# A change to a kernel

A Trainium2 kernel in raw Bass. Each change is traced through the code before it is run; then its result is given, and at the end why.

## The inputs

From the reference program:

~~~python
D_MODEL = 1024
BATCH = 1
SEQ = 256
DEPTH = 1
MEM_LEN = 256
HEAD_DIM = 64
MIX_WIDTH = D_MODEL
DA_WIDTH = MIX_WIDTH // 2
SB_WIDTH = MIX_WIDTH - DA_WIDTH
DA_HEADS = DA_WIDTH // (2 * HEAD_DIM)
DA_V = 2 * HEAD_DIM
SB_HEADS = SB_WIDTH // HEAD_DIM
DA_Q_COLS = DA_HEADS * 2 * HEAD_DIM
DA_K_COLS = DA_HEADS * 2 * HEAD_DIM
DA_V_COLS = DA_HEADS * DA_V
SB_COLS = SB_HEADS * HEAD_DIM
IN_COLS = DA_Q_COLS + DA_K_COLS + DA_V_COLS + 3 * SB_COLS
ROT_DIM = HEAD_DIM // 4
ROPE_THETA = 500000.0
X_HEADS = 4
X_HEAD_DIM = D_MODEL // X_HEADS
D_FF = 4 * D_MODEL
Q_BLOCK = 128
EPS = 1e-6
ROPE_THETA_2 = 10000.0
NORM_EPS = 1e-6
NEG = -1e30
NSA_HEADS = 12
NSA_KV_GROUPS = 3
NSA_HPG = NSA_HEADS // NSA_KV_GROUPS
CMP_BLOCK = 32
CMP_STRIDE = 16
CMP_HIDDEN = 256
SLC_BLOCK = 64
SLC_TOPK = 16
WIN_SIZE = 512
SLC_Q_BLOCK = 64
WIN_Q_BLOCK = 128
DIL_PAIRS = ((128, 1), (512, 4), (2048, 16))
DIL_GROUPS = len(DIL_PAIRS)
DIL_HPG = 4
DIL_HEADS = DIL_GROUPS * DIL_HPG
def setup_inputs(seed=0):
    out = dict(first_inputs(seed))
    for name, value in second_inputs(seed + 1).items():
        if name != "x":
            out[name + "_2"] = value
    return out
def setup_inputs(seed=0):
    import zlib
    import numpy as np
    out = dict(_drawn_inputs(seed))
    spreads = {}
    factors = {'lambda_k1': 3.127,
     'lambda_q2': 3.306,
     'g_subln': 4.834,
     'g_cross': 8.0,
     'g_mem': 8.0,
     'g_mlp': 3.211,
     'norm1_g_2': 7.557,
     'q_norm_a_2': 8.0,
     'k_norm_cmp_2': 8.0,
     'k_norm_slc_2': 8.0,
     'k_norm_win_2': 8.0,
     'cmp_k_pos_2': 5.913,
     'q_norm_b_2': 8.0,
     'k_norm_b_2': 8.0,
     'norm2_g_2': 8.825,
     'cmp_v_pos_2': 6.064}
    for name, (base, spread) in spreads.items():
        noise = np.random.default_rng([zlib.crc32(name.encode()), seed]).standard_normal(out[name].shape)
        drawn = base * np.exp(spread * noise) if base else spread * noise
        out[name] = __import__('jax').numpy.asarray(drawn.astype(out[name].dtype))
    for name, factor in factors.items():
        out[name] = (out[name] * factor).astype(out[name].dtype)
    return out
~~~

## The kernel

This version passes the check below. Parts that the changes do not touch are left out, as marked.

~~~python
import math
from contextlib import ExitStack
import numpy as np
import concourse.bass as bass
from concourse import mybir
D = 1024
S = 256
P = 128
NT = S // P
KT = D // P
HD = 64
EPS = 1e-6
# ... lines 13 to 29 left out
def constants():
# ... lines 31 to 51 left out
    for g, (win, dil) in enumerate(DIL):
# ... lines 53 to 58 left out
def build(nc, a, out):
# ... lines 60 to 62 left out
    with ctx:
        def sb(name, shape, dt=f32):
            return ctx.enter_context(nc.sbuf_tensor(name, shape, dt))
        def sem(name):
            return ctx.enter_context(nc.semaphore(name))
        RAW = [sb(f"raw{i}", [P, 2048]) for i in range(3)]
        HI = [sb(f"w_hi{i}", [P, 4096], f32r) for i in range(2)]
        LO = [sb(f"w_lo{i}", [P, 4096], f32r) for i in range(2)]
        XH = [sb(f"x_hi{i}", [P, 2048], f32r) for i in range(2)]
# ... lines 72 to 79 left out
        AR = sb("arena", [P, 16712])
# ... lines 81 to 88 left out
        def bank(b, n=1):
            return PS[:, 512 * b:512 * (b + n)]
# ... lines 91 to 96 left out
        u_qa, u_ka, u_va, u_vs = (AR[:, 1024 * i:1024 * i + 1024].rearrange("p (t c) -> p t c", t=NT)
# ... lines 98 to 102 left out
        xT, memT = AR[:, 5120:7168], AR[:, 12288:14336]
# ... lines 104 to 132 left out
        rstd_n = small(14)
        r45 = rstd_n[:, 10:12]
# ... lines 135 to 139 left out
        lams = small(2)
        lame = small(2)
# ... lines 142 to 173 left out
        msk_loaded, misc_loaded = sem("msk_loaded"), sem("misc_loaded")
        gain_loaded = [sem(f"gain_loaded{i}") for i in range(7)]
        out_stored = sem("out_stored")
# ... lines 177 to 183 stand in the diff
        w1_loaded = sem("w1_loaded")
        raw_used = sem("raw_used")
        idle_ready = sem("idle_ready")
# ... lines 187 to 200 left out
        lam_arg, lam_exp = sem("lam_arg"), sem("lam_exp")
# ... lines 202 to 238 left out
        strips, halves = [], []
        def col_strip(w, c0, width, mode, x):
            src = w[0].rearrange("(k p) n -> p k n", p=P)
            strips.append(dict(mode=mode, w=width, x=x))
            for q in range(2):
                halves.append((src[:, 4 * q:4 * q + 4, c0:c0 + width], 4 * width, len(strips) - 1))
        def row_strip(parts, x, k0, first=False, last=False, mode="acc"):
            strips.append(dict(mode=mode, w=D, x=x, k0=k0, first=first, last=last))
            for w, r0 in parts:
                src = w[0, r0:r0 + 2 * P, :].rearrange("(k p) n -> p k n", p=P)
                halves.append((src, 2048, len(strips) - 1))
# ... lines 250 to 261 left out
        for c, mode in enumerate(("tok", "tok", "tok", "T", "T", "tok")):
# ... lines 263 to 273 left out
        IN2 = len(strips)
        for c in range(9):
            if c == 5:
                RAW_W1 = len(halves)
                halves.append((a["cmp_k_w1_2"][0].rearrange("(k p) n -> p k n", p=P)[:, 0:8, :], 2048, None))
# ... lines 279 to 282 left out
        row_strip([(a["w_o_a_2"], 512), (a["w_o_b_2"], 0)], 0, 4, False, True, "mixed")
        for c in range(2):
            row_strip([(a["w_out_2"], 512 * c), (a["w_out_2"], 512 * c + 256)], 1, 4 * c, c == 0, c == 1)
# ... lines 286 to 295 stand in the diff
                    (u2[:, 1, 2560:4096].rearrange("p (k n) -> p k n", n=256), "cmp_v_w1_2", 6, 6),
                    (AR[:, 16200:16712].rearrange("p (k n) -> p k n", n=256), "cmp_v_w1_2", 12, 2),
                    (xn[:, 1, 512:1024].rearrange("p (k n) -> p k n", n=256), "cmp_v_w1_2", 14, 2)]
        half_of = {}
        for n, (_, _, s) in enumerate(halves):
# ... lines 301 to 310 stand in the diff
                continue
            else:
                banks = [0, 1, 2, 3]
            d["need_evac"] = max(pair_user[b] for b in banks)
            if d["mode"] in ("tok", "T") or d["last"]:
                evacs += 1
                d["evac"] = evacs
                for b in banks:
                    pair_user[b] = evacs
        HALVED = [s for s, d in enumerate(strips) if s and not d.get("last")]
# ... lines 321 to 325 left out
        BANKED = [s for s, d in enumerate(strips) if d.get("last")]
# ... lines 327 to 337 left out
        for t, hs in [(0, (0, 1)), (0, (2, 3)), (1, (0,)), (1, (1,)), (1, (2,)), (1, (3,))]:
            w = P * (t + 1)
            segs = []
            for c in range(2):
                for hh in hs:
                    r = slice(64 * c, 64 * c + 64)
                    segs.append(dict(
                        row=64 * c, qk=[(qaT[r, 256 * hh + P * t:256 * hh + P * t + P], kaT[r, 256 * hh:256 * hh + w])],
                        v=[u_va[:, k, P * hh:P * hh + P] for k in range(t + 1)], vw=P))
            units.append(dict(kind="diff", t=t, hs=hs, w=w, segs=segs, pr=pr1, mask=(w - P, maskb(C_CAUS, P))))
        U_X = len(units)
        for hh in range(4):
            qk = [[(qxT[:, 256 * k + P * t:256 * k + P * t + P], kmT[:, 256 * k:256 * k + 256])
                   for k in (2 * hh, 2 * hh + 1)] for t in range(NT)]
            units.append(dict(kind="cross", hs=(hh,), w=256, segs=[dict(qk=x) for x in qk], pr=pr1))
        U_A = len(units)
        for t in range(NT):
            w = P * (t + 1)
            n = 4 if t == 0 else 2
            for u in range(12 // n):
                hs = tuple(range(n * u, n * u + n, 2)) + tuple(range(n * u + 1, n * u + n, 2))
                segs = []
                for hh in hs:
                    r = slice(64 * (hh % 2), 64 * (hh % 2) + 64)
                    g = hh // 4
                    segs.append(dict(
                        row=r.start, qk=[(qbT[r, 256 * (hh // 2) + P * t:256 * (hh // 2) + P * t + P],
                             kbT[r, 256 * (hh // 2):256 * (hh // 2) + w])],
                        v=[u2[:, k, VB + 64 * hh:VB + 64 * hh + 64] for k in range(t + 1)], vw=64))
# ... lines 367 to 369 left out
        for t in range(NT):
            w = P * (t + 1)
            for u, branches in [(u, (0, 1)) for u in range(6)] if t == 0 else [(u, (b,)) for u in range(6) for b in range(2)]:
                hs = (2 * u, 2 * u + 1)
                segs = []
                for hh in hs:
                    r = slice(64 * (hh % 2), 64 * (hh % 2) + 64)
                    g = hh // 4
                    for b in branches:
                        vcol, kc = (VS, VW)[b], 768 * b + 256 * g
                        segs.append(dict(
                            row=r.start, qk=[(qT[r, 256 * (hh // 2) + P * t:256 * (hh // 2) + P * t + P], kT[r, kc:kc + w])],
# ... lines 382 to 400 left out
        def ya_cols(x, t):
            return x[0][:, 0:1024].rearrange("p (k u) -> p k u", u=S)[:, :, P * t:P * t + P]
# ... lines 403 to 419 left out
        def raw_wait(eng, n):
            eng.wait_ge(raw_loaded[n % 3], 16 * (n // 3 + 1))
# ... lines 422 to 424 left out
        def _(sp):
            sp.dma_start(gT, a["gT"]).then_inc(gT_loaded, 16)
            sp.dma_start(xT[:, 0:1024], a["xT"][:, 0:1024]).then_inc(xT_loaded[0], 16)
            misc = []
            for n, name in enumerate(("lambda_q1", "lambda_q2", "lambda_k1", "lambda_k2")):
                misc.append((lamv[:, 64 * n:64 * n + 64], a[name][0].partition_broadcast(P)))
            misc.append((gsub, a["g_subln"][0].rearrange("(p o) -> p o", o=1)))
            for n, name in enumerate(("q_norm_a_2", "k_norm_slc_2", "k_norm_win_2", "q_norm_b_2",
                                      "k_norm_b_2", "k_norm_cmp_2")):
                misc.append((gq[:, 64 * n:64 * n + 64], a[name][0].partition_broadcast(P)))
            for n, name in enumerate(("cmp_k_pos_2", "cmp_v_pos_2")):
                misc.append((vecs[16 * n:16 * n + 16, :], a[name][0].rearrange("(t q) d -> t (q d)", q=2)))
            for n, name in enumerate(("cmp_k_w2_2", "cmp_v_w2_2")):
# ... lines 438 to 441 left out
            for n, (src, size, s) in enumerate(halves):
                if n in W1_AT:
                    sp.wait_ge(norm_used, 4)
                    sp.wait_ge(tb_done, 16)
                    for dst, kv, k0, nk in W1_PARTS[2 * W1_AT.index(n):2 * W1_AT.index(n) + 2]:
                        src1 = a[kv][0].rearrange("(k p) n -> p k n", p=P)[:, k0:k0 + nk, :]
                        sp.dma_start(dst, src1).then_inc(w1_loaded, 16)
                if n in gains_at:
                    g = gains_at[n]
                    sp.wait_ge(norm_used, g - 1)
                    if g == 6:
# ... lines 453 to 476 stand in the diff
                            sp.dma_start(small_dst, small_src).then_inc(rope_loaded, 16)
                if n == 6:
                    sp.dma_start(memT, a["memT"]).then_inc(memT_loaded, 16)
                if n == 7:
                    sp.dma_start(memx, a["mem"].rearrange("o (t p) d -> p (o t) d", p=P)).then_inc(mem_loaded, 16)
                if n == 8:
                    sp.dma_start(msk, a["cst"][:, C_SMALL:C_ALL]).then_inc(msk_loaded, 16)
                with nc.allow_non_contiguous_dma(reason="one factor per partition"):
                    for small_dst, small_src in misc[6 * (n - 9):6 * (n - 8)] if 9 <= n <= 10 else []:
                        sp.dma_start(small_dst, small_src).then_inc(misc_loaded, 16)
            for b in range(4):
                t, c = b % 2, slice(512 * (b // 2), 512 * (b // 2) + 512)
                sp.wait_ge(res_done, b + 1)
                sp.dma_start(out[0, P * t:P * t + P, c], h[:, t, c]).then_inc(out_stored, 16)
            sp.wait_ge(out_stored, 64)
        @block.gpsimd
        def _(pool):
# ... lines 494 to 513 left out
            for s in range(NS):
# ... lines 515 to 517 left out
                if s == IN2 + 13:
                    pool.wait_ge(dl_weights, 1)
                    for t in range(NT):
# ... lines 521 to 525 left out
                        G.tensor_tensor(u2[:, t, 512:768], u2[:, t, 512:768], u2[:, t, 768:1024],
                                        ALU.add).then_inc(pool_step, 1)
                        pool.wait_ge(pool_step, 2 * t + 2)
# ... lines 529 to 539 stand in the diff
                            x = nc.gpsimd.tensor_tensor(LO[s % 2][:, 2048 * q + d0:2048 * q + d1], RAW[n % 3][:, d0:d1],
                                                        HI[s % 2][:, 2048 * q + d0:2048 * q + d1].bitcast(f32),
                                                        ALU.subtract)
                        if i == len(parts) - 1:
                            x.then_inc(lo_done, 1)
        @block.scalar
        def _(act):
# ... lines 547 to 551 left out
            def norm_stats(i, src):
# ... lines 553 to 558 left out
                nc.scalar.activation(y0_n[:, c], nr_n[:, c], ACT.Exp, scale=-0.5).then_inc(norm_sq, 1)
            strip_n = [0]
            def hi(s, part=None):
                assert s == strip_n[0]
                strip_n[0] += part != 0
                for q, n in enumerate(half_of[s]):
                    if part is not None and q != part:
# ... lines 566 to 573 stand in the diff
            fill = [0]
            def fill_hi(b0=0, b1=4):
                buf, done = FILLS[fill[0]]
                act.wait_ge(strip_done, done)
                for b in range(b0, b1):
                    t, kh = b % 2, b // 2
                    act.wait_ge(tb_done, tb[0] + 1)
                    dst = XH[buf][:, 1024 * kh:1024 * kh + 1024].rearrange("p (k u) -> p k u", u=S)
                    src = bank(tb_at(tb[0])).rearrange("p (k u) -> p k u", u=P)
                    nc.scalar.activation(dst[:, :, P * t:P * t + P], src, ACT.Copy).then_inc(tb_hi, 1)
# ... lines 584 to 594 left out
            def exps(n):
# ... lines 596 to 602 left out
                for i in range(last + 1):
                    c = slice(u["w"] * i, u["w"] * i + u["w"])
                    x = nc.scalar.activation(u["pr"][n % 2][:, c], sc[:, i // per, i % per, :], ACT.Exp,
# ... lines 606 to 610 left out
            nc.scalar.activation(lame[:, 0:1], eps, ACT.Copy)
            def split(buf, src, k0):
                for k in range(k0, k0 + 4):
                    c = slice(S * k, S * k + S)
                    nc.scalar.activation(XH[buf][:, c], src[:, c], ACT.Copy,
                                         scale=gT[:, KT * buf + k:KT * buf + k + 1]).then_inc(split_hi, 1)
# ... lines 617 to 646 stand in the diff
            hi(6)
            hi(7)
            for n in range(U_X):
# ... lines 650 to 652 left out
            def sb_to_hi(half):
                act.wait_ge(z_pv, 2 * half + 2)
                nc.scalar.activation(sb_cols(XH, half), bank(2), ACT.Copy).then_inc(sb_hi, 1)
            def ya_to_hi(t):
                act.wait_ge(ya_done, t + 1)
                nc.scalar.activation(ya_cols(XH, t), ya_tile, ACT.Copy, scale=gsub).then_inc(ya_hi, 1)
            hi(9)
            for half in range(2):
# ... lines 661 to 670 left out
                for j in js:
                    link(nc.scalar.activation(sbz[j % 2], sbz[j % 2], ACT.Exp, scale=-1.0))
# ... lines 673 to 677 left out
                if half == 0:
                    for j in js:
                        act.wait_ge(z_sp, j + 1)
                        nc.scalar.activation(XH[0][:, 768 * j:768 * j + 768], sbz[j], ACT.Copy).then_inc(z_hi, 1)
                    nc.scalar.activation(y0_s, y0_s, ACT.Exp, scale=-0.5).then_inc(sub_y0, 1)
                else:
                    ya_to_hi(1)
                for j in js:
# ... lines 686 to 688 left out
                    nc.scalar.activation(wide(sba[j % 2]), z_bank(j), ACT.Exp).then_inc(z_at, 1)
# ... lines 690 to 696 left out
            def cross_exps(n):
                act.wait_ge(mx_done, n + 1)
                act.wait_ge(tr_done, n - 1)
                for t in range(NT):
                    x = nc.scalar.activation(pr1[n % 2][:, 256 * t:256 * t + 256], cross_scores(n)[:, t, :], ACT.Exp,
# ... lines 702 to 704 left out
            def cross_scale(n):
                act.wait_ge(xden_done, n - U_X + 1)
                for t in range(NT):
                    p = pr1[n % 2][:, 256 * t:256 * t + 256]
                    x = nc.scalar.activation(p, p, ACT.Copy, scale=den[:, 4 * n + t:4 * n + t + 1])
                x.then_inc(xscale_done, 1)
            def cross_hi(n):
                act.wait_ge(pv_done, n + 1)
                nc.scalar.activation(cross_out(XH, n), bank(7), ACT.Copy).then_inc(xo_hi, 1)
# ... lines 714 to 732 left out
            def mlp(base, a0, abuf, before):
                for i in range(2, 16):
                    hi(base + i)
                    for j in range(8):
                        if up_strip(0, j) == i - 2:
# ... lines 738 to 740 left out
                            nc.scalar.activation(XH[abuf][:, c], act_q, ACT.Copy).then_inc(a_hi, 1)
# ... lines 742 to 755 left out
            nc.scalar.activation(lams[:, 0:1], ss_n[:, 11:12], ACT.Copy).then_inc(norm_sq, 1)
            act.wait_ge(hg_var, 2)
            link(nc.scalar.activation(nr_n[:, 8:12], t_nr1[:, 0:4], ACT.Ln))
            nc.scalar.activation(y0_n[:, 8:12], nr_n[:, 8:12], ACT.Exp, scale=-0.5).then_inc(norm_sq, 1)
# ... lines 760 to 762 left out
            for t in range(NT):
                nc.scalar.activation(h[:, t, :], hg[:, t, :], ACT.Copy,
                                     scale=rstd_n[:, 8 + t:9 + t]).then_inc(h_scaled, 1)
# ... lines 766 to 771 left out
            def head_roots(i, heads, n=1):
# ... lines 773 to 775 left out
                nc.scalar.activation(y0_h[:, 0:m], y0_h[:, 0:m], ACT.Exp, scale=-0.5).then_inc(hn_y0, n)
            hi(IN2 + 3, 1)
            act.wait_ge(evac_done, strips[IN2 + 1]["evac"])
# ... lines 779 to 781 left out
            act.wait_ge(evac_done, strips[IN2 + 3]["evac"])
# ... lines 783 to 797 left out
            nc.scalar.activation(y0_h[0:15, 0:3], y0_h[0:15, 0:3], ACT.Exp, scale=-0.5).then_inc(kc_y0, 1)
            hi(IN2 + 7)
            act.wait_ge(evac_done, strips[IN2 + 5]["evac"])
# ... lines 801 to 804 left out
            nc.scalar.activation(scb[:, :], scb[:, :], ACT.Exp).then_inc(cs_exp, 1)
            hi(IN2 + 9)
            act.wait_ge(evac_done, strips[IN2 + 6]["evac"])
# ... lines 808 to 811 left out
            for n in range(U_A, NU):
# ... lines 813 to 820 left out
                if n == U_N + 4:
                    act.wait_ge(dl_arg, 1)
                    nc.scalar.activation(dl[1], dl[1], ACT.Exp).then_inc(dl_exp, 1)
# ... lines 824 to 835 left out
        def _(dve):
# ... lines 837 to 879 left out
            def split_x(buf, src, k0=0, k1=KT):
                for k in range(k0, k1):
                    c = slice(S * k, S * k + S)
                    dve.wait_ge(split_hi, KT * buf + k + 1)
                    V.scalar_tensor_tensor(XL[buf][:, c], src[:, c], gT[:, KT * buf + k:KT * buf + k + 1],
                                           XH[buf][:, c].bitcast(f32), ALU.mult, ALU.subtract).then_inc(split_lo, 1)
            def fill_lo_block(b):
# ... lines 887 to 891 left out
                dst = XL[buf][:, c].rearrange("p (k u) -> p k u", u=S)[:, :, P * t:P * t + P]
                sub = XH[buf][:, c].bitcast(f32).rearrange("p (k u) -> p k u", u=S)[:, :, P * t:P * t + P]
                src = bank(tb_at(tb[0])).rearrange("p (k u) -> p k u", u=P)
                V.tensor_tensor(dst, src, sub, ALU.subtract).then_inc(tb_evac, 1)
# ... lines 896 to 905 left out
            def evac(s, dst, scale=None, rows=None, rb=False, rB=rB):
                d = strips[s]
                dve.wait_ge(strip_done, s + 1)
                src = bank(d["pair"], 2)
                if d["mode"] == "tok":
                    src = src.rearrange("p (t c) -> p t c", t=NT)[:, :, 0:d["w"]]
                if rows is not None:
                    V.tensor_tensor(dst, src, bc(rows.unsqueeze(2), [P, NT, d["w"]]), ALU.mult).then_inc(evac_done, 1)
                elif rb:
                    V.scalar_tensor_tensor(dst.rearrange("p (c u) -> p c u", u=S),
                                           src.rearrange("p (c u) -> p c u", u=S), scale,
                                           bc(rB.unsqueeze(1), [P, 4, S]), ALU.mult, ALU.mult).then_inc(evac_done, 1)
                elif scale is None:
                    V.tensor_copy(dst, src).then_inc(evac_done, 1)
                else:
                    V.tensor_scalar(dst, src, scale, None, ALU.mult).then_inc(evac_done, 1)
                dve.wait_ge(evac_done, d["evac"])
# ... lines 923 to 949 left out
            def row_scale(i):
                dve.wait_ge(norm_sq, i + 1)
                newton(rstd_n[:, 2 * i:2 * i + 2], ss_n[:, 2 * i:2 * i + 2], y0_n[:, 2 * i:2 * i + 2], D)
            def broadcast_rstd(i, dst, rB=rB):
                for t in range(NT):
                    x = V.tensor_scalar(diag[:, P * t:P * t + P], ident, rstd_n[:, 2 * i + t:2 * i + t + 1], None,
                                        ALU.mult)
                    x.then_inc(diag_ready, 1)
                bcasts[0] += 1
                dve.wait_ge(rb_done, bcasts[0])
                V.tensor_scalar(rB, dst[:, 0:S], -1.0, None, ALU.mult).then_inc(rb_taken, 1)
                dve.wait_ge(rb_taken, bcasts[0])
            V.memset(idle_in[:, :], 0.0).then_inc(idle_ready, 1)
# ... lines 963 to 976 stand in the diff
            inv = cst[:, C_INV:C_INV + 8]
            base = rp[:, 0:32].rearrange("p (s t f) -> p s t f", s=2, t=NT)
            for sc in range(2):
# ... lines 980 to 986 left out
                link(V.scalar_tensor_tensor(ang, rn, -piece, cur, ALU.mult, ALU.add))
                cur = ang
            link(V.tensor_scalar(ang[:, 16:32], ang[:, 16:32], math.pi / 2, None, ALU.add))
# ... lines 990 to 997 stand in the diff
                tmp = [rp[:, 128 * i:128 * i + 128].rearrange("p (t m f) -> p t m f", t=NT, m=8) for i in range(4)]
                sc = scs.rearrange("p (s t f) -> p s t f", s=2, t=NT)
                sn = bc(sc[:, 0].unsqueeze(2), [P, NT, 8, 8])
                cs = bc(sc[:, 1].unsqueeze(2), [P, NT, 8, 8])
                link(V.tensor_tensor(tmp[0], x1, cs, ALU.mult))
                link(V.tensor_tensor(tmp[1], x2, sn, ALU.mult))
                link(V.tensor_tensor(tmp[2], x2, cs, ALU.mult))
# ... lines 1005 to 1017 stand in the diff
                    tb_take(lambda src: V.tensor_scalar(dst[:, 512 * b:512 * b + 512], src, scale, None, ALU.mult))
            dve.wait_ge(msk_loaded, 16)
            V.tensor_copy(mbf[:, P:], msk).then_inc(masks_ready, 1)
            V.tensor_copy(identb, ident).then_inc(masks_ready, 1)
            dve.wait_ge(memT_loaded, 16)
            split_x(1, memT, 0, 4)
            evac(4, ksT, 1.0, rb=True)
            row_scale(1)
            split_x(1, memT, 4, 8)
            broadcast_rstd(1, bank(7), rBm)
            evac(5, u_vs, rows=rstd_n[:, 0:2])
# ... lines 1029 to 1068 left out
            def early_diff(i):
                if i == 2:
                    evac(6, kmT[:, 0:1024], 1.0, rb=True, rB=rBm)
            def hook_diff(i):
                if i == 7:
                    evac(7, kmT[:, 1024:2048], 1.0, rb=True, rB=rBm)
            dve.wait_ge(misc_loaded, 11 * 16)
            link(V.tensor_scalar(gsub, gsub, 1.0 - LAM_INIT, None, ALU.mult))
            dve.wait_ge(lam_exp, 1)
            link(V.tensor_tensor(nlam, lame[:, 1:2], lame[:, 0:1], ALU.subtract))
# ... lines 1079 to 1090 left out
            def ya_to_lo(t):
                dve.wait_ge(ya_hi, t + 1)
                V.scalar_tensor_tensor(ya_cols(XL, t), ya_tile, gsub, ya_cols(XH, t).bitcast(f32),
                                       ALU.mult, ALU.subtract).then_inc(ya_lo, 1)
            def sb_to_lo(half):
                dve.wait_ge(sb_hi, half + 1)
                V.tensor_tensor(sb_cols(XL, half), bank(2), sb_cols(XH, half).bitcast(f32),
                                ALU.subtract).then_inc(sb_lo, 1)
            for half in range(2):
# ... lines 1100 to 1106 left out
                if half == 0:
                    for j in range(2):
                        dve.wait_ge(z_hi, j + 1)
                        c = slice(768 * j, 768 * j + 768)
                        V.tensor_tensor(XL[0][:, c], sbz[j], XH[0][:, c].bitcast(f32), ALU.subtract).then_inc(z_lo, 1)
# ... lines 1112 to 1114 left out
                evac(8 + half, vm[:, :, 512 * half:512 * half + 512], rows=rstd_n[:, 2:4])
# ... lines 1116 to 1118 left out
            row_scale(2)
            broadcast_rstd(2, bank(7))
            evac(12, qxT[:, 0:1024], 0.0625, rb=True)
# ... lines 1122 to 1131 left out
            def cross_lo(n):
                dve.wait_ge(xo_hi, n - U_X + 1)
                V.tensor_tensor(cross_out(XL, n), bank(7), cross_out(XH, n).bitcast(f32),
                                ALU.subtract).then_inc(post_done, 1)
# ... lines 1136 to 1140 left out
            evac(13, qxT[:, 1024:2048], 0.0625, rb=True)
# ... lines 1142 to 1156 left out
            row_scale(3)
            broadcast_rstd(3, bank(0))
            def activate(j, done, a0, abuf, i=None):
# ... lines 1160 to 1162 left out
                V.scalar_tensor_tensor(act_q.rearrange("p (c u) -> p c u", u=S),
                                       bank(4 + 2 * (j % 2), 2).rearrange("p (c u) -> p c u", u=S), 0.0,
                                       bc(rB.unsqueeze(1), [P, 4, S]), ALU.max, ALU.mult).then_inc(up_evac, 1)
# ... lines 1166 to 1171 left out
                V.tensor_tensor(XL[abuf][:, c], act_q, XH[abuf][:, c].bitcast(f32), ALU.subtract).then_inc(a_lo, 1)
# ... lines 1173 to 1387 left out
            V.tensor_tensor(s3, s3, bc(smax.unsqueeze(2), [P, 24, CMP_N]), ALU.subtract).then_inc(cs_arg, 1)
# ... lines 1389 to 1442 left out
            def gate_evac(g):
                s = IN2 + 9 + g
                dve.wait_ge(strip_done, s + 1)
                src = bank(strips[s]["pair"], 2).rearrange("p (t c) -> p t c", t=NT)
                V.tensor_tensor(u2[:, :, gate_cols[g]:gate_cols[g] + 512], src,
                                bc(r45.unsqueeze(2), [P, NT, 512]), ALU.mult).then_inc(evac_done, 1)
                dve.wait_ge(evac_done, strips[s]["evac"])
# ... lines 1450 to 1456 left out
            def dilation_max():
                dve.wait_ge(dl_ln, 1)
                link(V.tensor_tensor(dl[1], dl[0], dil_nm, ALU.subtract))
                link(V.tensor_reduce(d8v[0], lse.rearrange("p t g i -> p t i g"), AX.X, ALU.max))
                V.tensor_tensor(lse, lse, bc(d8v[0].unsqueeze(2), [P, NT, 3, 4]), ALU.subtract).then_inc(dl_arg, 1)
# ... lines 1462 to 1502 left out
            row_scale(6)
            broadcast_rstd(6, bank(0))
            mlp(MLP2, 8, 1)
            residual(NS - 1, None)
        @block.tensor
        def _(pe):
# ... lines 1509 to 1523 left out
            def three(dst, xh, xl, wh, wl, start, stop, w_stationary):
                pairs = [(xh, wh), (xh, wl), (xl, wh)] if not w_stationary else [(xh, wh), (xl, wh), (xh, wl)]
                for i, (x, w) in enumerate(pairs):
                    l, r = (w, x) if w_stationary else (x, w)
                    last = T.matmul(dst, l, r, start=start and i == 0, stop=stop and i == 2,
                                    skip_group_check=w_stationary)
                return last
            def steps_of(s):
                m = strips[s]["mode"]
                outer = NT if m == "tok" else 4
                inner = 4 if m in ("acc", "down", "mixed") else KT
                parts = 2 if s in HALVED else 1
                inner //= parts
                return [(o, inner * z + k) for z in range(parts) for o in range(outer) for k in range(inner)]
            def strip(s, first=0, last=None, fill_waits={}, i=None, evac_wait=True):
                def at(count, per_turn):
                    return count if i is None else i * per_turn + count
                steps = steps_of(s)
                last = len(steps) if last is None else last
                d = strips[s]
                m, w = d["mode"], d["w"]
                hi_, lo_ = HI[s % 2], LO[s % 2]
# ... lines 1546 to 1551 stand in the diff
                        ups[0] += 1
                    elif d["need_evac"] and evac_wait:
                        pe.wait_ge(evac_done, d["need_evac"])
                    if m == "down":
                        a_n[0] += 1
                        pe.wait_ge(a_lo, at(a_n[0], 2))
                b0 = 4 + 2 * (d["j"] % 2) if m == "up" else d.get("pair", 0)
                for n_step, (o, k) in enumerate(steps[first:last]):
                    if n_step in fill_waits:
                        pe.wait_ge(tb_evac, fill_waits[n_step])
                    if first + n_step == (len(steps) // 2 if s in HALVED else 2 if m in ("acc", "down", "mixed") else 4):
                        pe.wait_ge(lo_done, at(los(half_of[s][1]), 8))
                    if m == "tok":
                        c = 2048 * (k // 4) + w * (k % 4)
                        x0 = S * k + P * o
                        x = three(bank(b0 + o)[:, 0:w], xh[:, x0:x0 + P], xl[:, x0:x0 + P],
                                  hi_[:, c:c + w], lo_[:, c:c + w], k == 0, k == KT - 1, False)
                    elif m in ("T", "up"):
                        c = 2048 * (k // 4) + w * (k % 4) + P * o
                        dst = PS[:, 512 * b0 + S * o:512 * b0 + S * o + S]
                        x = three(dst, xh[:, S * k:S * k + S], xl[:, S * k:S * k + S],
                                  hi_[:, c:c + P], lo_[:, c:c + P], k == 0 and o % 2 == 0, k == KT - 1, True)
                    else:
                        t, n = o % 2, o // 2
                        c = 1024 * k + 512 * n
                        x0 = S * (d["k0"] + k) + P * t
# ... lines 1578 to 1582 left out
                        x = three(bank(b), xh[:, x0:x0 + P], xl[:, x0:x0 + P],
                                  hi_[:, c:c + 512], lo_[:, c:c + 512], start, stop, False)
                        if d["last"] and k == 3 and o < 3:
                            x.then_inc(bank_done, 1)
                    if s in HALVED and first + n_step == len(steps) // 2 - 1:
                        x.then_inc(half_done, 1)
                if last == len(steps):
# ... lines 1590 to 1625 left out
            def broadcast_rstd(dst):
                bcasts[0] += 1
                pe.wait_ge(diag_ready, 2 * bcasts[0])
                T.matmul(dst[:, 0:S], negones, diag, start=True, stop=True).then_inc(rb_done, 1)
            def head_T(src, n_pairs):
                for b in range(n_pairs // 2):
                    dst = tb_bank()
                    for q in range(4):
                        pair, t = 2 * b + q // 2, q % 2
                        last = T.transpose(dst[:, P * q:P * q + P], src(pair, t), ident)
                    last.then_inc(tb_done, 1)
            def unit_loop(n0, n1, hook):
                for i in range(n0, n1 + 2):
                    if i < n1:
# ... lines 1640 to 1643 left out
                        if mask is not None:
                            c, m = mask
                            wide = m.shape[1]
                            for r in range(2):
                                T.matmul(sc[:, r, :, c:c + wide], identb, m.unsqueeze(1).broadcast_to([P, per, wide]),
                                         start=True, stop=False, skip_group_check=True)
                        for k in range(per):
                            for r in range(2):
                                qk = u["segs"][per * r + k]["qk"]
                                for x, (q, kk) in enumerate(qk):
                                    first = mask is None and k == 0 and x == 0
                                    last = T.matmul(sc[:, r, k, :], q, kk, start=first, stop=x == len(qk) - 1,
                                                    skip_group_check=True)
# ... lines 1657 to 1669 left out
                    if i - 2 >= n0:
# ... lines 1671 to 1677 left out
                        for si, sg in enumerate(u["pv"]):
# ... lines 1679 to 1687 left out
            def mlp_products(s0, s1):
                filled_strip(s0)
                strip(s0 + 1, 0, 12)
                broadcast_rstd(bank(0))
# ... lines 1692 to 1699 left out
                if s1 == NS:
                    strip(s1 - 1)
                    return
                pe.wait_ge(up_evac, 8)
# ... lines 1704 to 1729 stand in the diff
            first_strip()
            strip(1)
# ... lines 1732 to 1738 stand in the diff
                head_T(lambda pair, t: u[:, t, P * pair:P * pair + P], 4)
            strip(4)
            strip(5)
            pe.wait_ge(masks_ready, 2)
            pe.wait_ge(tb_evac, tb[0])
            broadcast_rstd(bank(7))
            pe.wait_ge(evac_done, strips[2]["evac"])
            pe.wait_ge(split_lo, 2 * KT)
            def hook1(i):
# ... lines 1748 to 1751 left out
                if i == 0:
                    pe.wait_ge(rb_taken, 2)
                    pe.wait_ge(evac_done, strips[5]["evac"])
            unit_loop(0, U_X, hook1)
            def z_scores(j):
# ... lines 1757 to 1759 left out
                for hh in range(2):
                    T.matmul(b[:, hh, :].rearrange("p (s c) -> p s c", c=P)[:, 0:3:2, :], identb,
                             maskb(C_STR, P).unsqueeze(1).broadcast_to([P, 2, P]), start=True, stop=False,
                             skip_group_check=True)
                for kt in range(2):
                    for hh in range(2):
                        r = slice(64 * hh, 64 * hh + 64)
                        last = T.matmul(b[:, hh, 256 * kt:256 * kt + S - P * kt],
                                        ksT[r, S * j + P * kt:S * j + P * kt + P], qsT[r, S * j + P * kt:S * j + S],
                                        start=False, stop=True, skip_group_check=True)
                last.then_inc(z_done, 1)
            def z_sums(j):
                b = z_bank(j)
                if j < 2:
                    pe.wait_ge(tri_ready, 1)
                    c = 768 * j
                    parts = [(z_hi, XH[0][:, c:c + 768], tri2[:, 0:P], tri2[:, P:2 * P]),
                             (z_lo, XL[0][:, c:c + 768], tri2[:, 0:P], tri2[:, P:2 * P])]
                else:
                    parts = [(z_sp, sbz[j % 2], tri, negones)]
                for ready, sp, within, after in parts:
                    pe.wait_ge(ready, j + 1)
                    for hh in range(2):
                        T.matmul(b[:, hh, :], within, sp[:, 384 * hh:384 * hh + 384], start=False, stop=True,
                                 skip_group_check=True)
                        last = T.matmul(b[:, hh, P:S], after, sp[:, 384 * hh + S:384 * hh + 384],
                                        start=False, stop=True, skip_group_check=True)
                last.then_inc(z_cum, 1)
            def z_out(j):
# ... lines 1789 to 1792 left out
                o = bank(2)[:, S * (j % 2):S * (j % 2) + S]
                for k in range(2):
                    for hh in range(2):
                        c, a = 64 * (2 * j + hh), 384 * hh
                        last = T.matmul(o[64 * hh:64 * hh + 64, P * k:S], u_vs[:, k, c:c + 64],
                                        w[:, a + S * k:a + S + P * k], start=k == 0, stop=k == 1, skip_group_check=True)
                last.then_inc(z_pv, 1)
            pe.wait_ge(post_done, U_X)
            for half in range(2):
# ... lines 1802 to 1818 left out
                pe.wait_ge(evac_done, strips[7]["evac"])
# ... lines 1820 to 1828 left out
            broadcast_rstd(bank(7))
            def cross_products(n):
                pe.wait_ge(ex_done, n - 1)
                for t, sg in enumerate(units[n]["segs"]):
                    for x, (q, kk) in enumerate(sg["qk"]):
                        last = T.matmul(cross_scores(n)[:, t, :], q, kk, start=x == 0, stop=x == 1)
                last.then_inc(sc_done, 1)
            def cross_transposes(n):
                pe.wait_ge(xscale_done, n - U_X + 1)
                pe.wait_ge(pt_done, n)
                for t in range(NT):
                    for k in range(NT):
                        last = T.transpose(bank(6)[:, S * k + P * t:S * k + P * t + P],
                                           pr1[n % 2][:, 256 * t + P * k:256 * t + P * k + P], ident)
                last.then_inc(tr_done, 1)
            def cross_values(n):
                pe.wait_ge(pt_done, n + 1)
                pe.wait_ge(post_done, n)
                hh, pt = n - U_X, pr1[2 + n % 2]
                for d in range(2):
                    for k in range(NT):
                        c = 256 * hh + P * d
                        last = T.matmul(bank(7)[:, S * d:S * d + S], vm[:, k, c:c + P], pt[:, S * k:S * k + S],
# ... lines 1852 to 1854 left out
            pe.wait_ge(evac_done, strips[12]["evac"])
# ... lines 1856 to 1864 left out
            pe.wait_ge(evac_done, strips[13]["evac"])
# ... lines 1866 to 1901 left out
            raw_wait(pe, RAW_W1)
# ... lines 1903 to 1971 left out
            def hook2(i):
                k = i - U_A
                if k == 0:
                    pe.wait_ge(evac_done, strips[IN2 + 10]["evac"])
# ... lines 1976 to 2033 left out
~~~

## The check

Each version is built for the chip and then run in the instruction-level simulator with its race detector on. The run must end, and the outputs must be finite and agree with the reference within bounds. A version can fail by a data race, a semaphore race, a deadlock, NaN or inf, wrong values, a read of memory that it has not written, or a refusal by the build. The simulator fills memory that was never written with NaN and refuses most reads of bytes that still belong to an earlier tile. The race detector takes semaphore waits and drains, with what follows from them, as order. Queue order serves between TensorE's matmuls and transposes, except in the row-tile case below; on another engine it does not order a compute instruction's write after an earlier compute instruction's read, whatever the distance. It also counts as data races, when nothing orders them, two engines on one PSUM bank and 32-partition quadrant, reads included; two matmuls from different row tiles of one tiling mode into one bank and quadrant; and two Pool instructions in which different Q7 cores both read or both write the same 16 partitions, the cores being counted from each operand's start partition. A wait on an engine's compute instruction covers its earlier compute instructions. Most reads of SBUF or PSUM bytes last written under another tensor's name are refused, padding included.

## Change 1, to the kernel above

~~~diff
--- before.py
+++ after.py
@@ -177,7 +177,7 @@
         hi_done = sem("hi_done")
         lo_done = sem("lo_done")
         lo_first = sem("lo_first")
-        raw_first, gT_loaded, memT_loaded = sem("raw_first"), sem("gT_loaded"), sem("memT_loaded")
+        raw_part, gT_loaded, memT_loaded = sem("raw_part"), sem("gT_loaded"), sem("memT_loaded")
         rope_loaded = sem("rope_loaded")
         xT_loaded = [sem("xT_loaded0"), sem("xT_loaded1")]
         split_hi, split_lo = sem("split_hi"), sem("split_lo")
@@ -286,10 +286,16 @@
         MLP2 = len(strips)
         mlp_strips(a["w_up_2"], a["w_down_2"], 0, 1)
         NS = len(strips)
-        def pieces(q, size):
-            return [(0, size // 2), (size // 2, size)] if q == 0 else [(0, size)]
+        def pieces(s, q, size):
+            return [(0, size // 2), (size // 2, size)] if q == 0 or s < 2 else [(0, size)]
+        HI_COUNT = {}
+        for s in range(NS):
+            for q in range(2):
+                for i in range(len(pieces(s, q, 2))):
+                    HI_COUNT[s, q, i] = len(HI_COUNT) + 1
         def los(n):
-            return n + 1 - (n >= 1) - (n >= RAW_W1)
+            return n - 1 - (n >= RAW_W1)
+        LO_SHARED = {1: 5, 2: 6}
         W1_PARTS = [(kT.rearrange("p (k n) -> p k n", n=256), "cmp_k_w1_2", 8, 6),
                     (gbuf[1][:, 512:1024].rearrange("p (k n) -> p k n", n=256), "cmp_k_w1_2", 14, 2),
                     (u2[:, 0, 2560:4096].rearrange("p (k n) -> p k n", n=256), "cmp_v_w1_2", 0, 6),
@@ -301,10 +307,10 @@
             if s is not None:
                 half_of.setdefault(s, []).append(n)
         W1_AT = (half_of[IN2 + 2][1], half_of[IN2 + 3][0], half_of[IN2 + 3][1])
-        evacs, pair_user, turn = 0, {0: 0, 1: 0, 2: 0, 3: 0}, 0
+        evacs, pair_user, turn = 0, {b: 0 for b in range(6)}, 0
         for s, d in enumerate(strips):
             if d["mode"] in ("tok", "T"):
-                d["pair"] = 0 if 6 <= s <= 9 or IN2 + 11 <= s < IN2 + 13 else 2 * (turn % 2)
+                d["pair"] = 4 if s == 2 else 0 if 6 <= s <= 9 or IN2 + 11 <= s < IN2 + 13 else 2 * (turn % 2)
                 turn += 1
                 banks = [d["pair"], d["pair"] + 1]
             elif d["mode"] == "up":
@@ -453,24 +459,24 @@
                         sp.wait_ge(gates_in, 2)
                     sp.dma_start(gbuf[g % 2][:, :], gain_src(g)).then_inc(gain_loaded[g], 16)
                 if n >= 3:
-                    if n - 3 < 2:
-                        sp.wait_ge(lo_first, n - 2)
-                    if n - 3 == 0:
-                        sp.wait_ge(lo_done, 1)
-                    elif n - 3 == 1:
-                        pass
+                    if n in (3, 4):
+                        sp.wait_ge(lo_first, 2 * (n - 2))
                     elif n - 3 == RAW_W1:
                         sp.wait_ge(raw_used, 1)
                     else:
                         sp.wait_ge(lo_done, los(n - 3))
+                    if n in (5, 7):
+                        sp.wait_ge(lo_first, 5 if n == 5 else 6)
                 dst = RAW[n % 3][:, 0:size].rearrange("p (k n) -> p k n", k=src.shape[1])
-                if n == 0:
-                    sp.dma_start(dst[:, 0:2, :], src[:, 0:2, :]).then_inc(raw_first, 16)
-                    sp.dma_start(xT[:, 1024:2048], a["xT"][:, 1024:2048]).then_inc(xT_loaded[1], 16)
+                if n < 3:
+                    sp.dma_start(dst[:, 0:2, :], src[:, 0:2, :]).then_inc(raw_part, 16)
                     dst, src = dst[:, 2:4, :], src[:, 2:4, :]
                 sp.dma_start(dst, src).then_inc(raw_loaded[n % 3], 16)
-                if n == 2:
+                if n == 0:
+                    sp.dma_start(xT[:, 1024:2048], a["xT"][:, 1024:2048]).then_inc(xT_loaded[1], 16)
+                if n == 3:
                     sp.dma_start(h[:, :, :], a["x"].rearrange("o (t p) d -> p (o t) d", p=P)).then_inc(x_loaded, 16)
+                if n == 4:
                     sp.dma_start(cst[:, :], a["cst"][:, 0:C_SMALL]).then_inc(cst_loaded, 16)
                     with nc.allow_non_contiguous_dma(reason="one position per partition"):
                         for small_dst, small_src in rope:
@@ -529,11 +535,13 @@
                         G.tensor_tensor(xn[:, t, 768:1024], u2[:, t, 512:768], u2[:, t, 1024:1280],
                                         ALU.add).then_inc(dl_mixed, 1)
                 for q, n in enumerate(half_of[s]):
-                    if s == 0 and q == 1:
+                    parts = pieces(s, q, halves[n][1])
+                    if s == 0:
                         continue
-                    parts = pieces(q, halves[n][1])[:1 if s == 0 else 2]
+                    if q == 0 and s in LO_SHARED:
+                        parts = parts[:1]
                     for i, (c0, c1) in enumerate(parts):
-                        pool.wait_ge(hi_done, 3 * s + 2 * q + i + 1)
+                        pool.wait_ge(hi_done, HI_COUNT[s, q, i])
                         size = 2048 if MLP1 + 2 <= s < IN2 or s >= MLP2 + 2 else 512
                         for d0 in range(c0, c1, size):
                             d1 = min(d0 + size, c1)
@@ -566,8 +574,11 @@
                         continue
                     if s >= 2:
                         weights_free(act, s - 2, q)
-                    raw_wait(act, n)
-                    for c0, c1 in pieces(q, halves[n][1]):
+                    for i, (c0, c1) in enumerate(pieces(s, q, halves[n][1])):
+                        if i == 0 and n == 2:
+                            act.wait_ge(raw_part, 48)
+                        else:
+                            raw_wait(act, n)
                         nc.scalar.activation(HI[s % 2][:, 2048 * q + c0:2048 * q + c1], RAW[n % 3][:, c0:c1],
                                              ACT.Copy).then_inc(hi_done, 1)
             tb = [0]
@@ -617,30 +628,36 @@
             act.wait_ge(gT_loaded, 16)
             act.wait_ge(xT_loaded[0], 16)
             split(0, xT, 0)
-            act.wait_ge(raw_first, 16)
-            nc.scalar.activation(HI[0][:, 0:1024], RAW[0][:, 0:1024], ACT.Copy).then_inc(hi_done, 1)
+            def first_hi(n, i):
+                if i == 0:
+                    act.wait_ge(raw_part, 16 * (n + 1))
+                else:
+                    raw_wait(act, n)
+                nc.scalar.activation(HI[0][:, 2048 * n + 1024 * i:2048 * n + 1024 * i + 1024],
+                                     RAW[n][:, 1024 * i:1024 * i + 1024], ACT.Copy).then_inc(hi_done, 1)
+            first_hi(0, 0)
+            first_hi(0, 1)
             act.wait_ge(xT_loaded[1], 16)
             split(0, xT, 4)
-            raw_wait(act, 0)
-            nc.scalar.activation(HI[0][:, 1024:2048], RAW[0][:, 1024:2048], ACT.Copy).then_inc(hi_done, 1)
-            raw_wait(act, 1)
-            nc.scalar.activation(HI[0][:, 2048:4096], RAW[1][:, 0:2048], ACT.Copy).then_inc(hi_done, 1)
+            first_hi(1, 0)
+            first_hi(1, 1)
             strip_n[0] = 1
             hi(1)
             act.wait_ge(x_loaded, 16)
             norm_stats(0, h)
-            act.wait_ge(lam_arg, 1)
-            nc.scalar.activation(lame, lams, ACT.Exp).then_inc(lam_exp, 1)
             hi(2)
+            hi(3, 0)
             act.wait_ge(rope_arg, 2)
             nc.scalar.activation(scs, ang, ACT.Sin).then_inc(rope_sin, 1)
-            hi(3)
+            hi(3, 1)
             act.wait_ge(memT_loaded, 16)
             split(1, memT, 0)
             split(1, memT, 4)
             hi(4, 0)
             act.wait_ge(mem_loaded, 16)
             norm_stats(1, memx)
+            act.wait_ge(lam_arg, 1)
+            nc.scalar.activation(lame, lams, ACT.Exp).then_inc(lam_exp, 1)
             hi(4, 1)
             tb[0] += 4
             hi(5)
@@ -963,14 +980,26 @@
             V.memset(eps, EPS).then_inc(rope_arg, 1)
             dve.wait_ge(rope_arg, 1)
             dve.wait_ge(gT_loaded, 16)
-            for loaded in xT_loaded:
-                dve.wait_ge(loaded, 16)
-            split_x(0, xT)
+            def lo_part(s, q, i):
+                c0 = 2048 * q + 1024 * i
+                n = 2 * s + q
+                dve.wait_ge(hi_done, HI_COUNT[s, q, i])
+                V.tensor_tensor(LO[s % 2][:, c0:c0 + 1024], RAW[n % 3][:, 1024 * i:1024 * i + 1024],
+                                HI[s % 2][:, c0:c0 + 1024].bitcast(f32), ALU.subtract).then_inc(lo_first, 1)
+            dve.wait_ge(xT_loaded[0], 16)
+            split_x(0, xT, 0, 4)
             signal(norm_used, 2)
-            for n_hi, raw, c0, c1 in ((2, 0, 1024, 2048), (3, 1, 2048, 4096)):
-                dve.wait_ge(hi_done, n_hi)
-                V.tensor_tensor(LO[0][:, c0:c1], RAW[raw][:, c0 - 2048 * raw:c1 - 2048 * raw],
-                                HI[0][:, c0:c1].bitcast(f32), ALU.subtract).then_inc(lo_first, 1)
+            lo_part(0, 0, 0)
+            lo_part(0, 0, 1)
+            dve.wait_ge(xT_loaded[1], 16)
+            split_x(0, xT, 4, 8)
+            lo_part(0, 1, 0)
+            lo_part(0, 1, 1)
+            lo_part(1, 0, 1)
+            row_scale(0)
+            evac(0, u_qa, rows=rstd_n[:, 0:2])
+            lo_part(2, 0, 1)
+            evac(1, u_ka, rows=rstd_n[:, 0:2])
             dve.wait_ge(cst_loaded, 16)
             dve.wait_ge(rope_loaded, 5 * 16)
             link(V.tensor_copy(posf, posi[:, :]))
@@ -990,8 +1019,6 @@
             V.tensor_scalar(ang, ang, PI_LOW, -PI_LOW, ALU.min, ALU.max).then_inc(rope_arg, 1)
             link(V.tensor_tensor(lamp, lamv[:, 0:128], lamv[:, 128:256], ALU.mult))
             V.tensor_reduce(lams, lamp.rearrange("p (a c) -> p a c", a=2), AX.X, ALU.add).then_inc(lam_arg, 1)
-            row_scale(0)
-            evac(0, u_qa, rows=rstd_n[:, 0:2])
             def rope1(u):
                 v = u.rearrange("p t (m c) -> p t m c", c=HD)
                 x1, x2 = v[:, :, :, 0:8], v[:, :, :, 8:16]
@@ -1005,13 +1032,12 @@
                 link(V.tensor_tensor(tmp[3], x1, sn, ALU.mult))
                 link(V.tensor_tensor(x1, tmp[0], tmp[1], ALU.subtract))
                 V.tensor_tensor(x2, tmp[2], tmp[3], ALU.add).then_inc(qk_ready, 1)
-            evac(1, u_ka, rows=rstd_n[:, 0:2])
             dve.wait_ge(rope_sin, 1)
             rope1(u_qa)
             evac(2, u_va, rows=rstd_n[:, 0:2])
             dve.wait_ge(qk_ready, 1)
             rope1(u_ka)
-            broadcast_rstd(0, bank(4))
+            broadcast_rstd(0, bank(6))
             evac(3, qsT, 0.125, rb=True)
             for x, dst, scale in ((0, qaT, 0.125), (1, kaT, 1.0)):
                 for b in range(2):
@@ -1546,6 +1572,8 @@
                 xh, xl = XH[d["x"]], XL[d["x"]]
                 if first == 0:
                     pe.wait_ge(lo_done, at(los(half_of[s][0]), 8))
+                    if s in LO_SHARED:
+                        pe.wait_ge(lo_first, LO_SHARED[s])
                     if m == "up":
                         if d["j"] >= 2 or ups[0] >= 8:
                             pe.wait_ge(up_evac, at(ups[0] - 1, 2))
@@ -1704,26 +1732,21 @@
                 last_strip(s1 - 1)
             def first_strip():
                 d, hi_, lo_, xh, xl = strips[0], HI[0], LO[0], XH[0], XL[0]
-                steps = [(o, k, 512 * k, S * k + P * o) for o, k in steps_of(0)]
-                for o, k, c, x0 in steps:
-                    if o == 0:
-                        pe.wait_ge(split_hi, k + 1)
-                        if k in (0, 2, 4):
-                            pe.wait_ge(hi_done, 1 + k // 2)
-                    T.matmul(bank(d["pair"] + o), xh[:, x0:x0 + P], hi_[:, c:c + 512], start=k == 0, stop=False,
-                             skip_group_check=True)
-                for o, k, c, x0 in steps:
-                    if o == 0:
-                        pe.wait_ge(split_lo, k + 1)
-                    T.matmul(bank(d["pair"] + o), xl[:, x0:x0 + P], hi_[:, c:c + 512], start=False, stop=False,
-                             skip_group_check=True)
-                for o, k, c, x0 in steps:
-                    if o == 0 and k == 0:
-                        pe.wait_ge(lo_done, 1)
-                    if o == 0 and k in (2, 4):
-                        pe.wait_ge(lo_first, k // 2)
-                    last = T.matmul(bank(d["pair"] + o), xh[:, x0:x0 + P], lo_[:, c:c + 512], start=False, stop=k == 7,
-                                    skip_group_check=True)
+                xs = {"h": xh, "l": xl}
+                ws = {"h": hi_, "l": lo_}
+                order = [("hh", 0), ("lh", 0), ("hh", 2), ("lh", 2), ("hl", 0), ("hl", 2),
+                         ("hh", 4), ("lh", 4), ("hh", 6), ("lh", 6), ("hl", 4), ("hl", 6)]
+                for (x, w), k0 in order:
+                    if w == "h":
+                        pe.wait_ge(hi_done, 1 + k0 // 2)
+                    else:
+                        pe.wait_ge(lo_first, 1 + k0 // 2)
+                    pe.wait_ge(split_hi if x == "h" else split_lo, k0 + 2)
+                    for k in (k0, k0 + 1):
+                        for o in range(NT):
+                            last = T.matmul(bank(d["pair"] + o), xs[x][:, S * k + P * o:S * k + P * o + P],
+                                            ws[w][:, 512 * k:512 * k + 512], start=x + w == "hh" and k == 0,
+                                            stop=x + w == "hl" and k == 7, skip_group_check=True)
                 last.then_inc(strip_done, 1)
             pe.wait_ge(idle_ready, 1)
             keep_busy(7, 44)
@@ -1732,7 +1755,7 @@
             strip(2)
             strip(3)
             pe.wait_ge(cst_loaded, 16)
-            broadcast_rstd(bank(4))
+            broadcast_rstd(bank(6))
             pe.wait_ge(rb_taken, 1)
             pe.wait_ge(qk_ready, 2)
             for u in (u_qa, u_ka):
~~~

### Trace

1. The hunks in order.
 - Semaphore `raw_first` becomes `raw_part`.
 - `pieces` takes `s`; `HI_COUNT` and `LO_SHARED` are new; `los` changes.
 - `pair_user` grows to six banks; strip 2 moves to banks 4 and 5.
 - SP: new reload waits for RAW[0..2]; split first loads for n = 0, 1, 2, all on `raw_part`; `xT` second half, `h` and `cst` move.
 - Pool: strip 0 skipped, half a piece of strips 1 and 2 left to DVE, waits by `HI_COUNT`.
 - ACT `hi`: a wait per piece, with `raw_part` 48 for n = 2.
 - ACT prologue: `first_hi`; the lambda Exp moves; `hi(3)` is cut in two.
 - DVE: `lo_part` six times; `row_scale(0)`, `evac(0)`, `evac(1)` move earlier; the broadcast moves to bank 6.
 - PE: `LO_SHARED` wait, new `first_strip` order, bank 6.

2. `HI_COUNT` by hand. s = 0 gives 1, 2, 3, 4. s = 1 gives 5, 6, 7, 8. s = 2 gives 9, 10 for q = 0 and 11 for q = 1. s = 3 gives 12, 13, 14. ACT issues `first_hi(0,0)`, `(0,1)`, `(1,0)`, `(1,1)`, then `hi(1)` with four pieces, then `hi(2)` with three. Increments and counts agree. Splitting `hi(3)` keeps order: `strip_n` moves only on part 1.

3. `los`. Pool increments `lo_done` once per half from half 2 on, since strip 0 is skipped. Half 2 gives 1, and `los(2)` = 1; half 3 gives 2. Half `RAW_W1` belongs to no strip, so one more is subtracted afterwards. `los(0)` and `los(1)` would be wrong, but n = 3 and 4 take the `lo_first` branch and `first_strip` does not call it. Closed.

4. `lo_first`. DVE issues `lo_part` for (0,0,0), (0,0,1), (0,1,0), (0,1,1), (1,0,1), (2,0,1), giving 1 to 6. `LO_SHARED` = {1: 5, 2: 6} matches. RAW slots: half 2 is RAW[2], half 4 is RAW[1], and `n % 3` gives these.

5. Reloads of RAW. n = 3 overwrites RAW[0] after `lo_first` 2, and that DVE part waited for `hi_done` 2, so ACT's reads are covered too. n = 4 waits for 4. n = 5 waits for `lo_done` 1 and `lo_first` 5. n = 6 waits for `los(3)` = 2. n = 7 waits for `los(4)` = 3 and `lo_first` 6. Each reader of each slot is covered.

6. Does DVE's LO[0] write for strip 2 race with strip 0's matmuls? It waits for `hi_done` 10. ACT reached that after `weights_free(act, 0, 0)`, whose body is left out, but which already guarded HI[0] and the Pool's LO[0] write. Order follows through that wait.

7. Deadlock. DVE's `row_scale(0)` needs `norm_sq` 1, which needs `x_loaded` at n = 3, which needs `lo_first` 2, issued earlier on DVE. `lo_part(2,0,1)` needs `hi_done` 10; ACT's `hi(2)` needs strip 0 done and RAW half 4, loaded after `lo_first` 4. `evac(1)` needs strip 1, which needs `lo_first` 5 and `lo_done` 2. `cst` and `rope` follow n = 4. `rope_arg` 2 comes after that, with ACT holding only `hi(3,1)` behind it. The Exp of `lams` waits for `lam_arg`, raised on DVE before `rope1`. No cycle appears.

8. Banks. Strips 0 to 5 get pairs 0, 2, 4, 2, 0, 2. Strip 3's `need_evac` is strip 1's evacuation, strip 4's is strip 0's. The broadcast into bank 6 does not touch strip 2's banks 4 and 5, which may still be awaiting `evac(2)`. `head_T` writes only after `qk_ready` 2, which DVE raises after `evac(2)`. The bank choice of `tb_at` is left out.

9. `first_strip`. For each bank the sole `start=True` is `hh` at k = 0 and the last `stop=True` is `hl` at k = 7. A weight piece of 1024 columns covers two k, and `1 + k0 // 2` gives 1 to 4 for both `hi_done` and `lo_first`. `split_hi` and `split_lo` wait for `k0 + 2`, which covers k0 and k0 + 1. DVE's second `split_x` waits for `xT_loaded[1]`. Closed.

10. `raw_part`. SP runs `sp.dma_start(dst[:, 0:2, :], src[:, 0:2, :]).then_inc(raw_part, 16)` for n = 0, 1 and 2. The only RAW waits stand under `if n >= 3`, so the printed lines order nothing between these three DMAs. All three can be in flight at once on one semaphore.

11. The waits are `act.wait_ge(raw_part, 16 * (n + 1))` in `first_hi`: 16 for RAW[0], 32 for RAW[1]; later 48 for RAW[2]. Can 16 be reached without DMA 0 landing? The Trainium skill's DMA page says that a DMA's 16 increments come from up to 16 engines that finish independently, that two DMAs in flight sharing one semaphore let a wait pass on the later one's increments, and it asks for one semaphore per in-flight slot. Eight from n = 0 with eight from n = 1, or all sixteen from n = 1, satisfy the wait. Only the 48 is unambiguous, being the total.

12. Does something else order them? `gT_loaded` and `xT_loaded[0]` belong to other DMAs. Being on the SP queue does not help: that page says completion is not FIFO per issuing engine. ACT's `raw_wait(act, 0)` for the second piece comes after `first_hi(0, 0)` has read `RAW[0][:, 0:1024]`. The gain branch would at most wait for `norm_used`, raised by another engine, not for `raw_part`.

13. Comparison with the other shared DMA semaphores printed: `misc_loaded` is awaited at 11*16, `rope_loaded` at 5*16, `out_stored` at 64, each the full total. `gain_loaded` and `xT_loaded` are arrays, and `raw_loaded` is one per slot with a reload gated by use. The old `raw_first` had a single DMA. The intermediate values 16 and 32 of `raw_part` are therefore a new kind of wait.

14. Weighing. Counts, slots, banks and wait cycles close. The first fault met is ACT's `wait_ge(raw_part, 16)`, in the first instructions of the kernel, which increments of three unordered DMAs can meet. It exists on every schedule as a missing order, even if values happen to come out right. The read of RAW[0] behind it is the data side of the same fault, so a data-race report is the second possibility. The forecast is a semaphore race.

Verdict before the run: it fails with a semaphore race (chance of passing: 10 in 100).

### Result

The version failed with a semaphore race.

~~~text
SemaphoreRace: Activation (I-975) waits for semaphore $119 raw_part >= 16, which can be met by SP (I-54) (incremented it to 16) and also by SP (I-59) (incremented it to 48): on hardware the wait may pass after either.
~~~

## Trying a fix

Steps 10 and 11 found this fault: I-975 is the Activation wait of `first_hi(0, 0)` for `raw_part` >= 16, I-54 and I-59 are first-piece loads of SP. The waits for 32 and, by the same slip, 48 share the counter; each of the three slots needs its own semaphore, awaited at 16.

~~~diff
--- before.py
+++ after.py
@@ -178,5 +178,6 @@
         lo_done = sem("lo_done")
         lo_first = sem("lo_first")
-        raw_part, gT_loaded, memT_loaded = sem("raw_part"), sem("gT_loaded"), sem("memT_loaded")
+        raw_part = [sem(f"raw_part{i}") for i in range(3)]
+        gT_loaded, memT_loaded = sem("gT_loaded"), sem("memT_loaded")
         rope_loaded = sem("rope_loaded")
         xT_loaded = [sem("xT_loaded0"), sem("xT_loaded1")]
@@ -470,5 +471,5 @@
                 dst = RAW[n % 3][:, 0:size].rearrange("p (k n) -> p k n", k=src.shape[1])
                 if n < 3:
-                    sp.dma_start(dst[:, 0:2, :], src[:, 0:2, :]).then_inc(raw_part, 16)
+                    sp.dma_start(dst[:, 0:2, :], src[:, 0:2, :]).then_inc(raw_part[n], 16)
                     dst, src = dst[:, 2:4, :], src[:, 2:4, :]
                 sp.dma_start(dst, src).then_inc(raw_loaded[n % 3], 16)
@@ -577,5 +578,5 @@
                     for i, (c0, c1) in enumerate(pieces(s, q, halves[n][1])):
                         if i == 0 and n == 2:
-                            act.wait_ge(raw_part, 48)
+                            act.wait_ge(raw_part[n], 16)
                         else:
                             raw_wait(act, n)
@@ -631,5 +632,5 @@
             def first_hi(n, i):
                 if i == 0:
-                    act.wait_ge(raw_part, 16 * (n + 1))
+                    act.wait_ge(raw_part[n], 16)
                 else:
                     raw_wait(act, n)
~~~

Each of the three semaphores now gets one increment of 16 from one DMA, so each wait at 16 can be met by that DMA alone. The slot numbers match RAW[0], RAW[1] and RAW[2]. Two more semaphores are taken, which the limit likely allows. The main risk is a second fault hidden by the early report, such as an order that rests on the left-out body of `weights_free` or on `tb_at`. Chance of passing: 72 in 100.

The patched version passed the check.

The run confirms that the missing order is cured. It tested the four hunks together and on no chip. Each load keeps its own count of 16, the three first pieces may still overlap, and no part of the change is given up. One phrase needs correcting: "by the same slip, 48". A wait for 48 was the full sum of the three increments and was not ambiguous; it needed an edit only because the semaphore was split.

## Why change 1 failed

The message says that the wait for 16 can be met by either of two loads. The deciding rule, on the DMA page of the Trainium skill, is that engines finish independently, so a later DMA in flight can fill a count below the full sum. Before the change one DMA alone raised `raw_first`, which protected the wait. A chip can be harmed: ACT could copy parts of RAW[0] before they land. This kernel was not run on a chip.

The trace in hindsight. The forecast before the run was right, and by the true cause: steps 10 and 11 decided it.

Step 1 is false in "half a piece": Pool leaves DVE one whole piece of each, `lo_part(1, 0, 1)` and `lo_part(2, 0, 1)`, as step 4 counts them.

Step 7 is false in "with ACT holding only `hi(3,1)` behind it": the memT splits, `hi(4, 0)`, `norm_stats(1, memx)` and the lambda Exp also follow. No cycle comes of it.

Step 12 is false in "would at most wait for `norm_used`": the branch also prints `sp.wait_ge(gates_in, 2)`. The conclusion stands.

Step 8 is false in "which may still be awaiting `evac(2)`": the broadcast matmul waits for `diag_ready`, which DVE raises in `broadcast_rstd(0, bank(6))`, after `evac(2)` and its closing wait on `evac_done`. Banks 4 and 5 are therefore already read by then, and the conclusion stands.

Step 6 rests on the unprinted body of `weights_free`, and step 8 leaves `tb_at` open. Step 13's full totals for `misc_loaded` and `rope_loaded` rest on left-out lines, and it passes over `w1_loaded`, which several DMAs share and whose waits are left out.

The pass of the patched version settles the doubts about counts, banks, reloads and cycles for the simulator only. No second fault was named.

To carry over. When several DMAs share a semaphore, as the parts of a split load may, check whether they can be in flight together: a wait below the sum of their increments can then pass on the wrong DMA. A DMA awaited on its own needs its own semaphore, unless the increments that its wait does not count are ordered after that wait or after the increments that it counts.
